# A change to a kernel

A Trainium2 kernel in raw Bass. Each change is traced through the code before it is run; then its result is given, and at the end why.

## The inputs

From the reference program:

~~~python
D_MODEL = 1024
BATCH = 1
SEQ = 512
DEPTH = 1
MLA_HEADS = 8
MLA_NOPE = 64
MLA_ROPE = 32
MLA_V = 64
MLA_Q_LORA = 512
MLA_KV_LORA = 256
DIL_HEADS = 8
DIL_HEAD_DIM = 64
DIL_PATTERNS = ((128, 1), (512, 4), (2048, 16))
DIL_WIDTH = DIL_HEADS * DIL_HEAD_DIM
MIX_WIDTH = MLA_HEADS * MLA_V + DIL_WIDTH
IN_COLS = MLA_Q_LORA + MLA_KV_LORA + MLA_ROPE + 3 * DIL_WIDTH
SPLITS = (MLA_Q_LORA,
          MLA_Q_LORA + MLA_KV_LORA,
          MLA_Q_LORA + MLA_KV_LORA + MLA_ROPE,
          MLA_Q_LORA + MLA_KV_LORA + MLA_ROPE + DIL_WIDTH,
          MLA_Q_LORA + MLA_KV_LORA + MLA_ROPE + 2 * DIL_WIDTH)
D_FF = 2816
CONV_WIDTH = 3
ROPE_THETA = 10000.0
EPS = 1e-6
Q_BLOCK = 128
NEG_INF = -1e30
N_META = 16
SSM_WIDTH = 1024
SSM_GROUP = 16
SSM_GROUPS = SSM_WIDTH // SSM_GROUP
SSM_STATE = 64
DT_MIN = 1e-3
DT_MAX = 1e-1
HGRN_WIDTH = 1024
HGRN_HEAD_DIM = 128
HGRN_HEADS = HGRN_WIDTH // HGRN_HEAD_DIM
HGRN_CHUNK = 16
_drawn_inputs = setup_inputs
def setup_inputs(seed=0):
    out = dict(first_inputs(seed))
    for name, value in second_inputs(seed + 1).items():
        if name != "x":
            out[name + "_2"] = value
    return out
def setup_inputs(seed=0):
    import zlib
    import numpy as np
    out = dict(_drawn_inputs(seed))
    spreads = {}
    factors = {'g_mix_norm': 8.0,
     'g_q_lat': 8.0,
     'g_kv_lat': 8.0,
     'g_mla_q_nope': 8.0,
     'g_mla_q_pe': 8.0,
     'g_mla_k_nope': 8.0,
     'g_mla_k_pe': 8.0,
     'g_dil_q': 8.0,
     'g_dil_k': 8.0,
     'g_ffn_norm': 2.914,
     'b_conv': 7.138,
     'mix_norm_g_2': 3.794,
     'ssm_lambda_re_2': 64.0,
     'ssm_lambda_im_2': 26.2,
     'ssm_log_dt_2': 27.784,
     'ssm_b_re_2': 36.216,
     'ssm_b_im_2': 36.768,
     'ssm_c_re_2': 37.024,
     'ssm_c_im_2': 36.824,
     'hgrn_norm_g_2': 26.353,
     'ffn_norm_g_2': 12.32,
     'conv_b_2': 25.539,
     'final_norm_g_2': 8.117}
    for name, (base, spread) in spreads.items():
        noise = np.random.default_rng([zlib.crc32(name.encode()), seed]).standard_normal(out[name].shape)
        drawn = base * np.exp(spread * noise) if base else spread * noise
        out[name] = __import__('jax').numpy.asarray(drawn.astype(out[name].dtype))
    for name, factor in factors.items():
        out[name] = (out[name] * factor).astype(out[name].dtype)
    return out
~~~

## The kernel

This version passes the check below. Parts that the changes do not touch are left out, as marked.

~~~python
from contextlib import ExitStack
import numpy as np
import concourse.bass as bass
from concourse import mybir
ALU = mybir.AluOpType
ACT = mybir.ActivationFunctionType
F32 = mybir.dt.float32
F32R = mybir.dt.float32r
I32 = mybir.dt.int32
P = 128
D = 1024
KD = D // P
META = 16
SEQ = 512
T1, T2 = SEQ, META + SEQ
HT2 = T2 // 2
QB = SEQ // P
# ... lines 18 to 28 left out
HD = 64
RD = 32
# ... lines 31 to 35 left out
UNIT = 1024
NST, NHL = 2, 4
# ... lines 38 to 55 left out
def host_constants():
    p = np.arange(P)
    ident = np.eye(P)
    ones = np.ones((P, P))
# ... lines 60 to 129 left out
        self.w_load = []
        for n, (kind, i, d) in enumerate(self.loads):
# ... lines 132 to 170 left out
def emit(nc, A, out):
    plan = make_plan()
    plan.close()
    ctx = ExitStack()
    with ctx:
        def sem(name):
            return ctx.enter_context(nc.semaphore(name))
        base = -(-nc.sbuf_base // 64) * 64
        end = nc.sbuf_usable_end
        def at(name, shape, off, dt=F32):
            n = 4 * int(np.prod(shape[1:]))
            assert base + off + n <= end, (name, base + off + n - end)
            return nc.alloc_sbuf_tensor_at(name, shape, dt, offset=base + off)
# ... lines 184 to 186 left out
        mod = at("mod", [P, 48], o + 2048)
        gsc = at("gsc", [P, 4, 8], o + 2240)
        csil = at("csil", [P, 8], o + 2368)
        small = at("small", [P, 64], o + 2400)
        o += 3072
        stage = [at(f"stage{i}", [P, UNIT], o + 4096 * i) for i in range(NST)]
        o += 4096 * NST
        whi = [at(f"whi{i}", [P, UNIT], o + 4096 * i, F32R) for i in range(NHL)]
        o += 4096 * NHL
        wlo = [at(f"wlo{i}", [P, UNIT], o + 4096 * i, F32R) for i in range(NHL)]
        o += 4096 * NHL
        xT = at("xT", [P, KD, T2], o)
        o += 4 * KD * T2
        NZU = 3
        ZUO = o
        zu = at("zu", [P, NZU, T2], o)
        o += 4 * NZU * T2
# ... lines 204 to 207 left out
        rs = at("rs", [P, T2], o)
        o += 4 * T2
        ZREG = o
        zhi = at("zhi", [P, KD, T2], o, F32R)
        zlo = at("zlo", [P, KD, T2], o + 4 * KD * T2, F32R)
        mhi = at("mhi", [P, KD, T1], ZREG, F32R)
        mlo = at("mlo", [P, KD, T1], ZREG + 16384, F32R)
        o += 8 * KD * T2
        FREE = o
# ... lines 217 to 223 stand in the diff
        prow = at("prow", [P, NBLK, P], ZREG)
        metar = at("metar", [META, D], ZREG + 8192)
        crows = at("crows", [KD, P], ZREG + 6144)
        xsq = at("xsq", [P, D], ZREG + 16384)
        diag = at("diag", [P, QB, P], ZREG + 20480)
        LAT = FREE + 38912 + 16384
        lhi = at("lhi", [P, 6, T1], LAT, F32R)
        llo = at("llo", [P, 6, T1], LAT + 12288, F32R)
        pb = at("pb", [P, 4, 2, T1], LAT)
        PT = at("PT", [P, 2, 2, T1], LAT + 16384)
        TAB = LAT + 24576
        tab = at("tab", [P, 4, T1], TAB)
        acol = [at(f"acol{i}", [P, 2, 256], TAB + 8192 + 2048 * i) for i in range(2)]
        posi = at("posi", [P, T1], TAB + 12288, I32)
        posf = at("posf", [P, T1], TAB + 14336)
        angt = at("angt", [P, 2, T1], TAB + 8192)
        asum = {g: at(f"asum{g}", [P, D], b) for g, b in ((2, TAB + 8192), (3, ZUO + 8192), (4, TAB + 8192), (5, TAB + 12288))}
        rtp = at("rtp", [P, 2, T1], TAB + 8192 + 4096)
        ring = [[at(f"ring{n}{i}", [P, D], b + 4096 * i) for i in range(RING)] for n, b in enumerate((FREE + 16384, ZUO))]
        wide_ring = ring[1] + [at(f"ring1{2 + i}", [P, D], TAB + 4096 * i) for i in range(2)]
        ghi = [at(f"ghi{i}", [P, 8, T2], FREE + 16896 * i, F32R) for i in range(2)]
        glo = [at(f"glo{i}", [P, 8, T2], FREE + 33792 + 16896 * i, F32R) for i in range(2)]
        ub = at("ub", [P, 2, 2 + T2], FREE + 67584)
        cv = at("cv", [P, 2, 2, T2], FREE + 67584 + 4256)
        R8 = 4 * KD * T2
        row = 4 * T2
        U5 = at("U5", [P, SG, NC5], FREE)
        Y5 = at("Y5", [P, SG, NC5], FREE)
        S5 = at("S5", [P, PAIRS, 2, NC5 + 1], FREE + R8)
        MC = FREE + R8 + 4 * PAIRS * 2 * (NC5 + 1)
        uD = [at(f"uD{i}", [P, LC, NC5], MC + row * i) for i in range(4)]
        WC = [at(f"WC{i}", [P, BP, 2, (LC + 1) * SH], MC + 4608 * i) for i in range(2)]
        TT = [at("TT0", [P, 2 * BP, P], MC + 9216), at("TT1", [P, 2 * BP, P], SQO)]
        tw = at("tw", [P, BP, (LC + 1) * SH], MC + 13312)
        MD = FREE + 50688
# ... lines 259 to 314 left out
        ps = ctx.enter_context(nc.psum_tensor("ps", [P, 8, 512], F32))
        def const(name, rows=P, n=P):
            return cst[0:rows, CONST[name]:CONST[name] + n]
        def col(name, k=0, rows=slice(0, P)):
            return par[rows, ROW[name] + k:ROW[name] + k + 1]
# ... lines 320 to 336 left out
        act_setup, dve_setup = sem("act_setup"), sem("dve_setup")
        ring_in = [sem(f"ring_in{i}") for i in range(RING)]
        landed = [sem(f"landed{i}") for i in range(NST)]
        hi_done, split_done = sem("hi_done"), sem("split_done")
# ... lines 341 to 347 stand in the diff
        a_link, v_link, p_link = sem("a_link"), sem("v_link"), sem("p_link")
        tab_ready, tab_done = sem("tab_ready"), sem("tab_done")
        gsq_done, gstat_mm, grs_done = sem("gsq_done"), sem("gstat_mm"), sem("grs_done")
        grot_mm, gcos_done, gsin_done, ghead_done = (sem("grot_mm"), sem("gcos_done"),
# ... lines 352 to 393 left out
        class Chain:
            def __init__(self, eng, sm):
                self.eng, self.sm, self.n, self.add = eng, sm, 0, None
            def __call__(self, ins):
                ins.then_inc(self.sm, 1)
# ... lines 399 to 451 left out
        def square(n, i):
            if n == 3:
                return sq3[:, i, :]
            T = T1 if n == 6 else T2
# ... lines 456 to 466 left out
        for name, n, t0, g, i0 in (("ql", 4, 14, -2, 0), ("kvl", 2, 12, -1, 0), ("dq", 4, 0, 0, 0), ("dk", 4, 4, 1, 0),
                                   ("qp", 2, 16, 2, 0), ("kpe", 1, 18, 2, 2), ("kn", 4, 12, 3, 0), ("qn01", 2, 8, 4, 0),
                                   ("qn23", 2, 10, 4, 2)):
            for j in range(n):
                RAW[plan.job0[name] + j] = (t0 + j, g, i0 + j)
# ... lines 472 to 474 left out
        J, U = plan.job0, plan.unit0
        SCAN_STEPS = NC5 - 2
        TS2 = [0, P, 2 * P, 3 * P, T2 - P]
        STEPS = [(kind, hp, i) for kind in ("dil", "mla") for hp in range(HEADS // 2) for i in range(QB)]
        NS = len(STEPS)
        def ring_slot(a):
            g = a // KD
# ... lines 482 to 487 stand in the diff
            c = base + 2 * (t % 4) + r
            return small[:, c:c + 1]
        FFNS = [dict(T=T1, up="w_up", down="w_down", cw="cw", cb="cb", key="b1", g2=40),
# ... lines 491 to 537 left out
        def stage_free(eng, n, i=None, step=4):
            if n < NST:
                return
            eng.wait_ge(split_done, plus(plan.loads[n - NST][1] + 1, i, step))
        def load_unit(eng, n, views):
            stage_free(eng, n)
            for part, src in views:
                eng.dma_start(part(stage[n % NST]), src).then_inc(landed[n % NST], 16)
# ... lines 546 to 552 left out
        def stream_rest(eng, n0, count, view):
# ... lines 554 to 556 left out
            with eng.Fori(0, count // 4 - 1) as i:
                for j in range(4):
                    n = n0 + j
                    eng.wait_ge(split_done, i * 4 + (plan.loads[n + 4 - NST][1] + 1))
                    src = view(i, j + 4)
                    k, c = src.shape[1], src.shape[2]
                    eng.dma_start(stage[n % NST][:, 0:k * c].rearrange("p (k c) -> p k c", k=k), src)\
                       .then_inc(landed[n % NST], 16)
        def ffn_loads(eng, f):
            up, down = kpn(A[f["up"]][0]), kpn(A[f["down"]][0])
            for kind, c, n in FFN_ORDER:
                n0 = plan.w_load[U[f["key"] + kind + str(c)]]
                if f["g2"] is None and (kind, c) == ("down", 2):
                    eng.wait_ge(marks, plan.full[J[f["key"] + "up2"] + 11])
# ... lines 571 to 581 left out
        def _(sp):
            sp.dma_start(cst[:, 0:3 * P], A["consts"][:, 0:3 * P]).then_inc(s_cst, 16)
            for t in range(QB):
                sp.dma_start(xrow[:, t, :], A["x"][0, t * P:(t + 1) * P, :]).then_inc(s_xin, 16)
# ... lines 586 to 687 left out
            sp.wait_ge(s_out, 16 * QB)
        @block.scalar
        def _(act):
            link = Chain(act, a_link)
            def split_hi(u, i=None, step=4):
                slot, value = plan.landed[plan.w_load[u]]
                act.wait_ge(landed[slot], plus(value, i, 16 * step // NST))
                if u >= NHL:
                    act.wait_ge(marks, plus(plan.free[u - NHL], i, step))
                act.activation(whi[u % NHL][:], stage[slot][:], ACT.Copy).then_inc(hi_done, 1)
            def square_tile(n, j):
# ... lines 699 to 701 left out
                T = T1 if n in (3, 6) else T2
                act.activation(square(n, 1 + j % 2 if j else 0), tok(xT, j, T), ACT.Square).then_inc(sq_done, 1)
# ... lines 704 to 715 left out
            def exp_half(n, h):
                c = half(n, h)
                act.wait_ge(rln_done, 2 * (n - 3) + h + 1)
                act.activation(rs[:, c], rs[:, c], ACT.Exp, scale=-0.5).then_inc(rs_done, 1)
            def z_half(n, h, k):
                s, u = NORMS[n], nbase[n] + KD * h + k
                act.wait_ge(zu_done, u + 1)
                act.activation(s["hi"](k)[:, half(n, h)], z_slot(n, u), ACT.Identity,
                               bias=s["shift"](k) if s["shift"] else 0.0).then_inc(zhi_done, 1)
            def norm(n):
# ... lines 726 to 731 left out
                for k in range(KD):
# ... lines 733 to 735 left out
                    elif k == 5:
# ... lines 737 to 739 left out
            act.dma_start(crows[:, :], A["c"][0].rearrange("(k p) -> k p", p=P)).then_inc(s_c, 16)
            for name, src, k in PARAMS:
                flat = A[src].rearrange("a b c -> (a b c)" if len(A[src].shape) == 3 else
                                        "a b -> (a b)" if len(A[src].shape) == 2 else "a -> a")
                v, r0, done = flat.rearrange("(r c) -> r c", c=P), ROW[name], 0
                while done < k:
                    b, p0 = divmod(r0 + done, P)
# ... lines 747 to 762 stand in the diff
                for u in plan.ahead(J[name] + j):
                    split_hi(u)
            def z_high(n, k):
                s, b = NORMS[n], nbase[n]
                act.wait_ge(zu_done, b + k + 1)
                act.activation(s["hi"](k), zu[:, (b + k) % NZU, 0:s["T"]], ACT.Identity,
                               bias=s["shift"](k) if s["shift"] else 0.0).then_inc(zhi_done, 1)
# ... lines 770 to 782 stand in the diff
            z_first(1)
            split_hi(3)
            z_first(2)
            z_first(3)
            def raw(name, j, split=True):
# ... lines 788 to 791 left out
                act.wait_ge(marks, plan.full[job])
# ... lines 793 to 801 left out
                if g < 0:
                    act.activation(HT[:, t, :], src, ACT.Copy).then_inc(emptied[job % 2], 1)
                else:
                    gain = GROUPS[g]["gain"][i]
                    act.activation(HT[:, t, :], src, ACT.Identity, scale=col(gain), bias=0.0).then_inc(emptied[job % 2], 1)
            def lat_scale(n):
                s = NORMS[n]
                act.wait_ge(stat_mm, sbase[n + 1])
                act.wait_ge(zu_done, nbase[n])
                link(act.activation(rs[:, 0:T1], ps[:, 3 + n, :], ACT.Ln, scale=1.0 / (s["K"] * P), bias=small[:, 0:1]))
                act.activation(rs[:, 0:T1], rs[:, 0:T1], ACT.Exp, scale=-0.5).then_inc(rs_done, 1)
# ... lines 813 to 818 left out
            def group_exp(g):
                n = len(GROUPS[g]["tiles"])
                act.wait_ge(gln_done, g + 1)
                act.activation(sqg[g % 2][:, 0:n, :], sqg[g % 2][:, 0:n, :], ACT.Exp, scale=-0.5).then_inc(grs_done, 1)
# ... lines 823 to 862 left out
            def value_out(name, j, V):
# ... lines 864 to 866 left out
                act.wait_ge(marks, plan.full[n])
                act.activation(V[:, j, :], acc(n, T1), ACT.Copy).then_inc(emptied[n % 2], 1)
# ... lines 869 to 881 left out
            for t in range(NS + 5):
# ... lines 883 to 886 left out
                if 3 <= t < NS + 3:
# ... lines 888 to 892 left out
                    act.activation(PT[:, q % 2, 0, 0:w], ps[:, 4, 0:w], ACT.Copy).then_inc(at_pt[0], 1)
                if t < NS:
                    exps(t, 1)
                if t >= 7 and t % QB == 3:
                    m = (t - 7) // QB
                    act.wait_ge(at_o, QB * m + QB)
                    act.activation(mhi[:, (m + 4) % 8, :], ps[:, 6 + m % 2, :], ACT.Copy).then_inc(mixhi, 1)
# ... lines 900 to 936 left out
            def up_job(f, c, job0, pair0, i, j):
                T, job = f["T"], job0 + j
                act.wait_ge(marks, plus(plan.full[job], i, 4))
# ... lines 940 to 944 left out
                act.activation(wide(ub[:, j % 2, 2:2 + T], T), acc(job, T), ACT.Copy).then_inc(emptied[job % 2], 1)
                if j % 2:
# ... lines 947 to 950 left out
                    if c == 2:
                        act.wait_ge(marks, plan.full[J[f["key"] + "down0"] + 7])
                    elif f["key"] != "b1":
                        act.wait_ge(marks, plan.full[J["b1down2"] + 7])
                    act.activation(ghi[c % 2][:, bass.ds(i * 2 + q, 1), 0:T].rearrange("p a t -> p (a t)"),
                                   cv[:, q, 1, 0:T], ACT.Copy).then_inc(ghi_done, 1)
# ... lines 957 to 974 left out
            def u_job(j):
# ... lines 976 to 979 left out
                for b in range(2):
                    ins = act.activation(uD[j % 4][:, :, b * NC5 // 2:(b + 1) * NC5 // 2],
# ... lines 982 to 998 left out
            def k_evac(b):
# ... lines 1000 to 1002 left out
                act.activation(K16[b % 2][:, :, :].rearrange("p (q r) k -> p r q k", r=2),
                               ps[0:SH, 6:8, :].rearrange("p r (q k) -> p r q k", k=P), ACT.Copy).then_inc(k_out, 1)
# ... lines 1005 to 1027 left out
            for b in range(NB5):
                act.wait_ge(y_mm, b + 1)
                act.activation(Y5[:, 8 * b:8 * b + 8, :].rearrange("p (q r) c -> p r q c", r=2),
                               ps[:, 4:6, 0:4 * NC5].rearrange("p r (q c) -> p r q c", c=NC5), ACT.Copy).then_inc(y_done, 1)
# ... lines 1032 to 1035 left out
            def gate_log(h):
                act.wait_ge(hgate_in[h // 2], 16)
                act.activation(LF[:, h, :], KH[:, h, :], ACT.Ln, scale=gsc[:, 3, h:h + 1],
                               bias=gsc[:, 2, h:h + 1]).then_inc(lf_done, 1)
            def gate_exps(h):
# ... lines 1041 to 1043 left out
                act.activation(ex[h % 2][:, :], LF[:, h, :], ACT.Exp).then_inc(ep_done, 1)
                act.wait_ge(ep_done, h + 1)
                act.activation(LF[:, h, :], LF[:, h, :], ACT.Exp, scale=-1.0).then_inc(em_done, 1)
# ... lines 1047 to 1063 left out
            def heads_out(h):
                act.wait_ge(o_mm, h + 1)
                act.activation(QH[:, h, 0:256], ps[:, 4, 0:256], ACT.Copy)
                act.activation(QH[:, h, 256:T2], ps[:, 5, 0:272], ACT.Copy).then_inc(o_done, 1)
# ... lines 1068 to 1070 left out
            for h in range(HEADS):
# ... lines 1072 to 1074 left out
                act.activation(ko[:, :, :].rearrange("p b d -> p (b d)"), ps[:, 6, :], ACT.Copy).then_inc(ko_done, 1)
# ... lines 1076 to 1082 left out
            act.wait_ge(marks, plan.full[J["gb"] + 7])
            act.wait_ge(gelu_done, KD)
            for k in range(KD):
                act.activation(zhi[:, k, :], y5[:, k, :], ACT.Copy).then_inc(yhi_done, 1)
# ... lines 1087 to 1089 left out
            def ya_high(j):
                act.wait_ge(ya_done, j + 1)
                act.activation(yahi[:, j, :], y5[:, j, :], ACT.Copy).then_inc(yahi_done, 1)
            act.wait_ge(o_mm, HEADS)
            for j in range(8):
                ahead("glu", j)
                if j % 2:
                    for h in (j - 1, j):
                        act.wait_ge(ostat_mm, h + 1)
                        act.activation(wide(KH[:, h, :], T2), ps[:, 4 + 2 * (h % 2):6 + 2 * (h % 2), 0:HT2], ACT.Ln,
                                       scale=1.0 / P, bias=small[:, 0:1]).then_inc(oln_done, 1)
                n = J["glu"] + j
                act.wait_ge(marks, plan.full[n])
# ... lines 1103 to 1109 left out
            for j in range(8):
                ahead("sp", j)
                if j == 0:
                    for h in range(HEADS):
                        act.activation(KH[:, h, :], KH[:, h, :], ACT.Exp, scale=-0.5).then_inc(ors_done, 1)
                if 2 <= j < 6:
                    for h in (2 * j - 4, 2 * j - 3):
                        act.wait_ge(og_done, h + 1)
                        act.activation(ybhi[:, h, :], QH[:, h, :], ACT.Copy).then_inc(ybhi_done, 1)
            act.wait_ge(marks, plan.full[J["glu"] + 7])
            for j in range(8):
                ahead("hp", j)
                if j:
                    act.wait_ge(mrg_done, j)
                    act.activation(zhi[:, j - 1, :], mrg[:, j - 1, :], ACT.Copy).then_inc(mrghi_done, 1)
            act.wait_ge(mrg_done, KD)
            act.activation(zhi[:, 7, :], mrg[:, 7, :], ACT.Copy).then_inc(mrghi_done, 1)
# ... lines 1127 to 1135 left out
            for h in range(2):
# ... lines 1137 to 1139 left out
                act.activation(r, r, ACT.Exp, scale=-0.5).then_inc(rs_done, 1)
                if h == 0:
                    square_last(6, 1)
                act.wait_ge(rs_done, RS0[6] + h + 1)
# ... lines 1144 to 1147 left out
        def _(pe):
            def job(n, u, lhs_rhs, T, last_i=None, i=None):
                pass
            def products(n, T, ks, w, x_hi, x_lo, fresh=None):
                last = None
                for b, t0, t1 in halves(T):
                    out = ps[:, 2 * (n % 2) + b, 0:t1 - t0]
                    for k in range(ks):
                        if fresh and b == 0:
                            pe.wait_ge(fresh[0], fresh[1] + k + 1)
                        for a, x in ((whi, x_hi), (whi, x_lo), (wlo, x_hi)):
                            last = pe.matmul(out, w(a, k), x(k, t0, t1), start=(k == 0 and a is whi and x is x_hi),
                                             stop=(k == ks - 1 and a is wlo))
                return last
            def gemm(name, j, x_hi, x_lo, T, ks=KD, i=None, fresh=None):
                n, u = J[name] + j, U[name] + j
                pe.wait_ge(split_done, plus(u + 1, i, 4))
# ... lines 1165 to 1167 left out
                    wait_emptied(pe, n, i)
                products(n, T, ks, lambda a, k: a[u % NHL][:, k * P:(k + 1) * P], x_hi, x_lo, fresh)\
                    .then_inc(marks, 1)
            def zx(part):
# ... lines 1172 to 1178 stand in the diff
                    pe.wait_ge(xt_done, k - 1)
# ... lines 1180 to 1200 stand in the diff
                wait_emptied(pe, job)
                off = META if n == 6 else 0
                for h in range(2):
                    c = job_half(n, h)
                    o = ps[:, 2 * (job % 2) + h, 0:c.stop - c.start]
                    for k in range(ks):
                        if (h, k) == (1, ks // 2):
                            half_stats(n, 0)
                        for a, x in ((whi, x_hi), (whi, x_lo), (wlo, x_hi)):
                            mm = pe.matmul(o, a[u % NHL][:, k * P:(k + 1) * P], x(k, off + c.start, off + c.stop),
                                           start=(k == 0 and a is whi and x is x_hi), stop=(k == ks - 1 and a is wlo))
# ... lines 1212 to 1237 left out
            def first_pair(n, name):
                s = NORMS[n]
                job, u = J[name], U[name]
                for j in range(2):
                    pe.wait_ge(split_done, u + j + 1)
                    wait_emptied(pe, job + j)
                for h in range(2):
                    c = half(n, h)
                    for k in range(KD):
                        pe.wait_ge(zlo_done, nbase[n] + KD * h + k + 1)
                        for j in range(2):
                            q = 2 * ((job + j) % 2)
                            o = ps[:, q, c] if n == 3 else ps[:, q + h, 0:c.stop - c.start]
                            for a, x in ((whi, zhi), (whi, zlo), (wlo, zhi)):
                                mm = pe.matmul(o, a[(u + j) % NHL][:, k * P:(k + 1) * P], x[:, k, c],
                                               start=(k == 0 and a is whi and x is zhi), stop=(k == KD - 1 and a is wlo))
# ... lines 1254 to 1267 stand in the diff
                pe.wait_ge(zlo_done, k + 1)
# ... lines 1269 to 1276 stand in the diff
                    if k == KD - 1:
                        mm.then_inc(marks, 1)
# ... lines 1279 to 1295 stand in the diff
                pe.wait_ge(ada_done, KD * (g - 1))
                if g > 2:
                    pe.wait_ge(mod_read, g - 2)
                else:
                    pe.wait_ge(gsin_done, len(ROTS))
                for k in range(KD):
                    mm = pe.matmul(ps[:, 3 if g < 4 else 7, k:k + 1], asum[g][:, k * P:(k + 1) * P], const("ones", n=1), start=True, stop=True)
                mm.then_inc(mod_mm, 1)
            def lat_stats(n):
                for k in range(NORMS[n]["K"]):
                    pe.wait_ge(sq_done, sbase[n] + k + 1)
                    pe.matmul(ps[:, 3 + n, :], const("ones"), sqg[n - 1][:, k, :], start=k == 0,
                              stop=k == NORMS[n]["K"] - 1).then_inc(stat_mm, 1)
            def tokens_out(name, units, jobs, xh, xl, ks, kw, starts=TS2, at={}):
                for j in range(jobs):
# ... lines 1311 to 1313 left out
                    for k in range(ks):
                        uu, o = (U[name] + k // kw) % NHL, (k % kw) * 512
                        if j == 0 and k % kw == 0:
                            pe.wait_ge(split_done, U[name] + k // kw + 1)
# ... lines 1318 to 1323 left out
            def group_stats(g):
                s = GROUPS[g]
                pe.wait_ge(gsq_done, TILES[g + 1])
                if g == 0:
                    pe.wait_ge(s_cst2, 16)
                    pe.wait_ge(rs_done, 3)
# ... lines 1330 to 1348 left out
            def several(name, j, ks, x):
                n, u = J[name] + j, U[name]
                pe.wait_ge(split_done, u + 1)
# ... lines 1352 to 1452 left out
            def ffn(b):
                f = FFNS[b]
                T = f["T"]
# ... lines 1456 to 1726 left out
        def _(dve):
            link = Chain(dve, v_link)
            def split_lo(u, i=None, step=4):
                dve.wait_ge(hi_done, plus(u + 1, i, step))
                dve.tensor_tensor(wlo[u % NHL][:], stage[plan.w_load[u] % NST][:], whi[u % NHL][:].bitcast(F32),
                                  ALU.subtract).then_inc(split_done, 1)
            def residual_last(n, gate):
                job = J[RES[n]] + 7
                for h in range(2):
                    if h == 0:
                        dve.wait_ge(half_mm, n - 2)
                    else:
                        dve.wait_ge(marks, plan.full[job])
# ... lines 1740 to 1742 left out
                    if gate is not None:
                        ins = dve.scalar_tensor_tensor(out=x, in0=o, scalar=mod[:, gate + 7:gate + 8], in1=x,
                                                       op0=ALU.mult, op1=ALU.add)
                    else:
                        ins = dve.tensor_tensor(x, o, x, ALU.add)
                    ins.then_inc(emptied[job % 2] if h else res_half, 1)
            def norm(n):
# ... lines 1750 to 1752 left out
                def low(h, k):
                    u, c = nbase[n] + KD * h + k, half(n, h)
                    dve.wait_ge(zhi_done, u + 1)
# ... lines 1756 to 1759 left out
                for h in range(2):
                    dve.wait_ge(rs_done, RS0[n] + h + 1)
                    for k in range(KD):
                        u, c = nbase[n] + KD * h + k, half(n, h)
                        dve.wait_ge(zlo_done, max(u - 5, nbase[n]))
                        dve.scalar_tensor_tensor(out=z_slot(n, u), in0=x_half(n, k, h), scalar=s["gain"](k),
                                                 in1=rs[:, c], op0=ALU.mult, op1=ALU.mult).then_inc(zu_done, 1)
# ... lines 1767 to 1784 left out
            def column(r, k):
                u = 4 * r + 2 * (k // 4)
                o, w, c = acol[r % 2][:, :, :], adab[:, u:u + 2, k % 4, :], csil[:, k:k + 1]
                if k % 4 == 0:
                    for v in (u, u + 1):
                        dve.wait_ge(bulk_in[v % 8], 16 * (v // 8 + 1))
                if k == 0:
                    if r >= 2:
                        dve.wait_ge(mod_mm, r - 1)
                    link(dve.tensor_scalar(o, w, c, None, ALU.mult))
                elif k < KD - 1:
                    link(dve.scalar_tensor_tensor(out=o, in0=w, scalar=c, in1=o, op0=ALU.mult, op1=ALU.add))
                else:
                    dve.scalar_tensor_tensor(out=o, in0=w, scalar=c, in1=o, op0=ALU.mult, op1=ALU.add).then_inc(acol_done, 1)
            def columns(r, k0, k1):
                for k in range(k0, k1):
                    column(r, k)
            def modulation(r):
# ... lines 1803 to 1832 stand in the diff
                s, b = NORMS[n], nbase[n]
                if b + k >= NZU:
                    dve.wait_ge(zlo_done, b + k - NZU + 1)
                dve.scalar_tensor_tensor(out=zu[:, (b + k) % NZU, 0:s["T"]], in0=s["src"](k), scalar=s["gain"](k),
                                         in1=rs[:, 0:s["T"]], op0=ALU.mult, op1=ALU.mult).then_inc(zu_done, 1)
            def z_low(n, k):
                s, b = NORMS[n], nbase[n]
                dve.wait_ge(zhi_done, b + k + 1)
                dve.scalar_tensor_tensor(out=s["lo"](k), in0=zu[:, (b + k) % NZU, 0:s["T"]],
                                         scalar=s["shift"](k) if s["shift"] else 0.0, in1=s["hi"](k).bitcast(F32),
                                         op0=ALU.add, op1=ALU.subtract).then_inc(zlo_done, 1)
            def z_low_first(k):
                dve.wait_ge(zhi_done, k + 1)
                dve.tensor_tensor(zlo[:, k, 0:T1], zu[:, k % NZU, 0:T1], zhi[:, k, 0:T1].bitcast(F32), ALU.subtract)\
                   .then_inc(zlo_done, 1)
            modulation(0)
            split_lo(0)
            split_lo(1)
            z_low_first(0)
            z_low_first(1)
            columns(1, 0, KD)
            for r in (1, 2):
                columns(r + 1, 0, 2)
                modulation(r)
# ... lines 1857 to 1871 stand in the diff
                dve.wait_ge(ring_in[a % RING], 16 * ((a - 16) // RING + 1))
                if k == 0:
                    dve.wait_ge(mod_mm, 4 if g < 4 else 5)
                    dve.tensor_scalar(asum[g][:, :], w[:, :], csil[:, k:k + 1], None, ALU.mult).then_inc(ada_done, 1)
# ... lines 1876 to 1879 left out
            def read_mod(g):
                dve.wait_ge(mod_mm, g + 3)
                dve.tensor_tensor(mod[:, KD * g:KD * g + KD], ps[:, 3 if g < 4 else 7, 0:KD],
                                  par[:, ROW["b_ada"] + KD * g:ROW["b_ada"] + KD * g + KD], ALU.add).then_inc(mod_read, 1)
            def ahead(name, j):
                for u in plan.ahead(J[name] + j):
                    split_lo(u)
            def rotated(g, p):
# ... lines 1888 to 1891 left out
                for m in range(n):
                    ins = dve.tensor_tensor(rtp[:, m, :], ps[:, 1 + 2 * m, :], tab[:, w + 1, :], ALU.mult)
                ins.then_inc(gsin_done, 1)
# ... lines 1895 to 1913 left out
            dve.wait_ge(rs_done, 2)
# ... lines 1915 to 1923 left out
            dve.wait_ge(rs_done, 3)
# ... lines 1925 to 1971 left out
            def masked(q, r):
                kind, hp, i = STEPS[q]
                w = (i + 1) * P
                scale = (HD + RD if kind == "mla" else HD) ** -0.5
# ... lines 1976 to 2008 left out
            def residual(job, T, gate, m, i, base):
                dve.wait_ge(marks, plus(plan.full[job], i, 4))
                x = xT[:, bass.ds(plus(m, i, 4), 1), META if T == T1 else 0:T2]
                x = wide(x.rearrange("p a t -> p (a t)"), T)
                if gate is not None:
                    ins = dve.scalar_tensor_tensor(out=x, in0=acc(job, T), scalar=mod[:, bass.ds(plus(gate + m, i, 4), 1)],
                                                   in1=x, op0=ALU.mult, op1=ALU.add)
                else:
                    ins = dve.tensor_tensor(x, acc(job, T), x, ALU.add)
                ins.then_inc(emptied[job % 2], 1)
# ... lines 2019 to 2239 left out
                link(dve.tensor_tensor(dtmp[:, :, :], const("ident", SH, SH).unsqueeze(1).to_broadcast(shape),
                                       Dg[:, 8 * b:8 * b + 8].unsqueeze(2).to_broadcast(shape), ALU.mult))
# ... lines 2242 to 2340 left out
            for h in range(HEADS):
# ... lines 2342 to 2359 left out
                for k in range(2):
                    ins = dve.copy_predicated(
# ... lines 2362 to 2364 left out
                ins.then_inc(sT_done, 1)
# ... lines 2366 to 2368 left out
            for k in range(KD):
                dve.wait_ge(yhi_done, k + 1)
                dve.tensor_tensor(zlo[:, k, :], y5[:, k, :], zhi[:, k, :].bitcast(F32), ALU.subtract).then_inc(ylo_done, 1)
            dve.wait_ge(ylo_done, KD)
            def ya_low(j):
                dve.wait_ge(yahi_done, j + 1)
                dve.tensor_tensor(yalo[:, j, :], y5[:, j, :], yahi[:, j, :].bitcast(F32), ALU.subtract).then_inc(yalo_done, 1)
# ... lines 2376 to 2384 left out
            for j in range(8):
# ... lines 2386 to 2401 left out
                dve.wait_ge(marks, plan.full[n])
# ... lines 2403 to 2405 left out
            def merged_low(j):
                dve.wait_ge(mrghi_done, j + 1)
                dve.tensor_tensor(zlo[:, j, :], mrg[:, j, :], zhi[:, j, :].bitcast(F32), ALU.subtract).then_inc(mrglo_done, 1)
            for j in range(8):
                ahead("hp", j)
                n, m = J["hp"] + j, KD + j
                dve.wait_ge(marks, plan.full[n])
# ... lines 2413 to 2427 left out
            for h in range(2):
# ... lines 2429 to 2433 left out
                dve.wait_ge(rs_done, RS0[6] + h + 1)
# ... lines 2435 to 2437 left out
        def _(pool):
            pool.dma_start(posi[:, :], A["positions"][0:1, :].to_broadcast([P, SEQ])).then_inc(s_pos, 16)
            pool.memset(small[:, 0:8], EPS).then_inc(pads, 1)
# ... lines 2441 to 2446 left out
            def ada_load(a):
                if a in (16, 17):
                    pool.wait_ge(mod_mm, 4)
                elif a in (24, 25):
# ... lines 2451 to 2453 left out
                elif 36 <= a < 42:
                    pool.wait_ge(ada_done, a - 19)
                    pool.wait_ge(ring_in[a % RING], 16 * ((a - 16) // RING))
                elif a >= 16 + RING:
                    pool.wait_ge(ada_done, a - 15 - RING)
# ... lines 2459 to 2473 stand in the diff
                pool.wait_ge(tab_done, 1)
                pool.tensor_tensor(HT[:, t0:t0 + n, :], HT[:, t0:t0 + n, :],
                                   tab[:, w:w + 1, :].to_broadcast([P, n, T1]), ALU.mult).then_inc(gcos_done, 1)
# ... lines 2477 to 2541 left out
            for k in range(2):
                ins = pool.memset(TT[k][:, :, :], 0.0)
            ins.then_inc(tt_zero, 1)
            for b in range(NB5):
# ... lines 2546 to 2555 left out
                pool.tensor_tensor(o, o, t, ALU.subtract).then_inc(wc_done, 1)
# ... lines 2557 to 2594 left out
            def value_rows(h, b):
# ... lines 2596 to 2598 left out
                else:
                    pool.wait_ge(dec_done, HEADS)
                    pool.wait_ge(marks, plan.full[J["i3"] + TB2 - 1])
# ... lines 2602 to 2657 left out
~~~

## The check

Each version is built for the chip and then run in the instruction-level simulator with its race detector on. The run must end, and the outputs must be finite and agree with the reference within bounds. A version can fail by a data race, a semaphore race, a deadlock, NaN or inf, wrong values, a read of memory that it has not written, or a refusal by the build. The simulator fills memory that was never written with NaN and refuses most reads of bytes that still belong to an earlier tile.

## Change 1, to the kernel above

~~~diff
--- before.py
+++ after.py
@@ -217,7 +217,6 @@
         HT = at("HT", [P, 19, T1], FREE)
         xrow = at("xrow", [P, QB, D], FREE)
         adab = at("adab", [P, NADA, 4, 256], FREE + 16384)
-        xn = at("xn", [P, KD, T1], FREE)
         Vm = at("Vm", [P, QB, 512], FREE + 38912)
         Vd = at("Vd", [P, QB, 512], FREE + 38912 + 8192)
         sqg = [at("sqg0", [P, NLN, T1], FREE + 38912 + 8192), at("sqg1", [P, NLN, T1], FREE + 38912)]
@@ -341,7 +340,7 @@
         marks = sem("marks")
         emptied = [sem(f"emptied{i}") for i in range(2)]
         ada_done, mod_mm, conv_mid = sem("ada_done"), sem("mod_mm"), sem("conv_mid")
-        prow_t = sem("prow_t")
+        start_mm = sem("start_mm")
         xt_mm, xt_done = sem("xt_mm"), sem("xt_done")
         sq_done, stat_mm, rs_done = sem("sq_done"), sem("stat_mm"), sem("rs_done")
         zu_done, zhi_done, zlo_done = sem("zu_done"), sem("zhi_done"), sem("zlo_done")
@@ -482,6 +481,9 @@
             return ring[0][a % RING] if g == 2 else wide_ring[a % 4] if g == 4 else ring[1][a % RING]
         SUM_STEPS = [t for t in range(HEADS // 2 * QB, NS) if t % QB >= 2]
         FIRST_BANK = (0, 2, 1, 3)
+        XN_AT = (2, 3, 6, 7, 8, 9, 10, 11)
+        def xn(k):
+            return ps[:, 5 + k % 3, :]
         def least(t, r):
             return small[:, 8 + 2 * (t % 4) + r:9 + 2 * (t % 4) + r]
         def total(t, r, base=16):
@@ -747,16 +749,18 @@
                     m = min(k - done, P - p0)
                     act.dma_start(prow[p0:p0 + m, b, :], v[done:done + m, :]).then_inc(s_par, 16)
                     done += m
-            act.wait_ge(prow_t, 1)
+            act.wait_ge(start_mm, 1)
             act.activation(csil[:, :], ps[:, 2, 0:KD], ACT.Silu).then_inc(act_setup, 1)
             act.wait_ge(pads, 1)
             act.wait_ge(s_xin, 16 * QB)
             for t in range(QB):
                 link(act.activation(xsq[:, :], xrow[:, t, :], ACT.Square, accum_out=small[:, 48 + t:49 + t]))
             link(act.activation(small[:, 52:56], small[:, 48:52], ACT.Ln, scale=1.0 / D, bias=small[:, 0:1]))
-            act.activation(small[:, 56:60], small[:, 52:56], ACT.Exp, scale=-0.5).then_inc(act_setup, 1)
-            act.wait_ge(prow_t, 2)
-            act.activation(rs[:, 0:T1], ps[:, 3, :], ACT.Copy).then_inc(rs_done, 1)
+            act.activation(small[:, 56:60], small[:, 52:56], ACT.Exp, scale=-0.5).then_inc(rs_done, 1)
+            for k in range(4, KD):
+                act.wait_ge(xt_done, 4)
+                act.wait_ge(xt_mm, k + 1)
+                act.activation(xT[:, k, META:T2], ps[:, 5 + k % 2, :], ACT.Copy).then_inc(xt_done, 1)
             split_hi(0)
             split_hi(1)
             def ahead(name, j):
@@ -770,13 +774,13 @@
             def z_first(r):
                 act.wait_ge(dve_setup, 4 + r)
                 for k in (2 * r, 2 * r + 1):
-                    act.wait_ge(zu_done, k + 1)
+                    act.wait_ge(start_mm, XN_AT[k])
                     if k < 6:
                         if k >= NZU:
                             act.wait_ge(zlo_done, k - NZU + 1)
-                        act.activation(zu[:, k % NZU, 0:T1], xn[:, k, :], ACT.Identity, scale=gsc[:, 0, k:k + 1],
+                        act.activation(zu[:, k % NZU, 0:T1], xn(k), ACT.Identity, scale=gsc[:, 0, k:k + 1],
                                        bias=mod[:, k:k + 1])
-                    act.activation(zhi[:, k, 0:T1], xn[:, k, :], ACT.Identity, scale=gsc[:, 0, k:k + 1],
+                    act.activation(zhi[:, k, 0:T1], xn(k), ACT.Identity, scale=gsc[:, 0, k:k + 1],
                                    bias=mod[:, k:k + 1]).then_inc(zhi_done, 1)
             z_first(0)
             split_hi(2)
@@ -1172,7 +1176,7 @@
                 return lambda k, a, b: part[:, k, a:b]
             pe.wait_ge(s_cst, 16)
             pe.wait_ge(s_c, 16)
-            pe.transpose(ps[:, 2, 0:KD], crows[:, :], const("ident", KD, KD)).then_inc(prow_t, 1)
+            pe.transpose(ps[:, 2, 0:KD], crows[:, :], const("ident", KD, KD)).then_inc(start_mm, 1)
             pe.wait_ge(s_xin, 16 * QB)
             for k in range(KD):
                 if k >= 2:
@@ -1180,21 +1184,30 @@
                 for t in range(QB):
                     mm = pe.transpose(ps[:, 5 + k % 2, t * P:(t + 1) * P], xrow[:, t, k * P:(k + 1) * P], const("ident"))
                 mm.then_inc(xt_mm, 1)
+            def scaled_turn(k):
+                if k == 2:
+                    pe.wait_ge(dve_setup, 3)
+                elif k > 2:
+                    pe.wait_ge(zhi_done, k - 2)
+                for t in range(QB):
+                    mm = pe.matmul(ps[:, 5 + k % 3, t * P:(t + 1) * P], xrow[:, t, k * P:(k + 1) * P], diag[:, t, :],
+                                   start=True, stop=True)
+                mm.then_inc(start_mm, 1)
             pe.wait_ge(dve_setup, 1)
-            for t in range(QB):
-                mm = pe.matmul(ps[:, 3, t * P:(t + 1) * P], const("ones"), diag[:, t, :], start=True, stop=True)
-            mm.then_inc(prow_t, 1)
+            pe.wait_ge(xt_done, KD)
+            scaled_turn(0)
+            scaled_turn(1)
             pe.wait_ge(s_par, 16 * n_par)
             pe.wait_ge(s_par2, 16 * n_par2)
             for b in range(NBLK):
                 r = min(P, NROWS - b * P)
                 mm = pe.transpose(ps[:, 1, b * P:b * P + r], prow[0:r, b, :], const("ident", r, r))
-            mm.then_inc(prow_t, 1)
+            mm.then_inc(start_mm, 1)
             pe.wait_ge(s_meta, 16)
             for k in range(KD):
                 mm = pe.transpose(ps[:, 7, k * META:(k + 1) * META], metar[:, k * P:(k + 1) * P],
                                   const("ident", META, META))
-            mm.then_inc(prow_t, 1)
+            mm.then_inc(start_mm, 1)
             def last_job(n, x_hi, x_lo, ks, between=None, behind=None):
                 job, u = J[RES[n]] + 7, U[RES[n]] + 7
                 pe.wait_ge(split_done, u + 1)
@@ -1254,14 +1267,13 @@
                             if (h, k) == (1, KD - 1):
                                 mm.then_inc(marks, 1)
             def block_sums(r):
-                if r in (1, 2):
-                    pe.wait_ge(xt_done, KD)
-                if r == 3:
-                    pe.wait_ge(dve_setup, 3)
+                if r:
+                    pe.wait_ge(dve_setup, 3 + r)
                 pe.wait_ge(acol_done, r + 1)
                 for i in range(2):
                     for kind in range(2):
-                        mm = pe.matmul(ps[:, 4 + r, 2 * i + kind:2 * i + kind + 1], acol[r % 2][:, kind, i * P:(i + 1) * P],
+                        c = 4 * r + 2 * i + kind
+                        mm = pe.matmul(ps[:, 4, c:c + 1], acol[r % 2][:, kind, i * P:(i + 1) * P],
                                        const("ones", n=1), start=True, stop=True)
                 mm.then_inc(mod_mm, 1)
             def first_products(k, jobs):
@@ -1269,8 +1281,6 @@
                 for j in jobs:
                     if k == 0:
                         pe.wait_ge(split_done, j + 1)
-                        if j == 3:
-                            pe.wait_ge(rs_done, 1)
                     for a, x in ((whi, zhi), (whi, zlo), (wlo, zhi)):
                         mm = pe.matmul(ps[:, FIRST_BANK[j], :], a[j][:, k * P:(k + 1) * P], x[:, k, 0:T1],
                                        start=(k == 0 and a is whi and x is zhi), stop=(k == KD - 1 and a is wlo))
@@ -1279,17 +1289,25 @@
             block_sums(0)
             first_products(0, (0, 1))
             first_products(1, (0, 1))
+            scaled_turn(2)
+            scaled_turn(3)
             block_sums(1)
             first_products(0, (2,))
             first_products(1, (2,))
+            scaled_turn(4)
+            scaled_turn(5)
             block_sums(2)
             first_products(2, (0, 1, 2))
             first_products(3, (0, 1, 2))
+            scaled_turn(6)
+            scaled_turn(7)
+            block_sums(3)
+            first_products(4, (0, 1, 2))
+            first_products(5, (0, 1, 2))
             for k in range(4):
                 first_products(k, (3,))
-            block_sums(3)
-            for k in range(4, KD):
-                first_products(k, (0, 1, 2))
+            first_products(6, (0, 1, 2))
+            first_products(7, (0, 1, 2))
             for k in range(4, KD):
                 first_products(k, (3,))
             def ada_sums(g):
@@ -1803,30 +1821,29 @@
                 dve.wait_ge(mod_mm, r + 1)
                 for i in range(2):
                     k = 2 * r + i
-                    link(dve.scalar_tensor_tensor(out=gsc[:, 0, k:k + 1], in0=ps[:, 4 + r, 2 * i:2 * i + 1],
+                    link(dve.scalar_tensor_tensor(out=gsc[:, 0, k:k + 1], in0=ps[:, 4, 4 * r + 2 * i:4 * r + 2 * i + 1],
                                                   scalar=mod[:, 8 + k:9 + k], in1=col("g_mix", k), op0=ALU.add, op1=ALU.mult))
-                    ins = dve.tensor_tensor(mod[:, k:k + 1], ps[:, 4 + r, 2 * i + 1:2 * i + 2], col("b_ada", k), ALU.add)
+                    ins = dve.tensor_tensor(mod[:, k:k + 1], ps[:, 4, 4 * r + 2 * i + 1:4 * r + 2 * i + 2], col("b_ada", k), ALU.add)
                     if i == 0:
                         link(ins)
                     else:
                         ins.then_inc(dve_setup, 1)
             dve.wait_ge(act_setup, 1)
-            for k in range(KD):
+            for k in range(4):
                 dve.wait_ge(xt_mm, k + 1)
                 dve.tensor_copy(xT[:, k, META:T2], ps[:, 5 + k % 2, :]).then_inc(xt_done, 1)
-                if k in (2, 4, 6):
-                    column(0, k // 2 - 1)
+            columns(0, 0, 3)
             dve.wait_ge(s_cst, 16)
-            dve.wait_ge(act_setup, 2)
+            dve.wait_ge(rs_done, 1)
             for t in range(QB):
                 ins = dve.tensor_scalar(diag[:, t, :], const("ident"), small[:, 56 + t:57 + t], None, ALU.mult)
             ins.then_inc(dve_setup, 1)
             columns(0, 3, KD)
-            dve.wait_ge(prow_t, 3)
+            dve.wait_ge(start_mm, 4)
             dve.tensor_copy(par[:, 0:NROWS], ps[:, 1, 0:NROWS]).then_inc(dve_setup, 1)
             dve.wait_ge(dve_setup, 2)
             link(dve.tensor_scalar(mod[:, 8:16], par[:, ROW["b_ada"] + 8:ROW["b_ada"] + 16], 1.0, None, ALU.add))
-            dve.wait_ge(prow_t, 4)
+            dve.wait_ge(start_mm, 5)
             dve.tensor_copy(xT[:, :, 0:META], ps[:, 7, 0:KD * META].rearrange("p (k t) -> p k t", k=KD))\
                .then_inc(dve_setup, 1)
             def z_unit(n, k):
@@ -1857,15 +1874,15 @@
                 columns(r + 1, 2, KD)
                 z_low_first(2 * r)
                 z_low_first(2 * r + 1)
+                split_lo(r + 1)
             modulation(3)
             dve.wait_ge(dve_setup, 7)
             for k in (6, 7):
-                dve.wait_ge(zu_done, k + 1)
+                dve.wait_ge(start_mm, XN_AT[k])
                 dve.wait_ge(zlo_done, k - NZU + 1)
-                link(dve.tensor_scalar(zu[:, k % NZU, 0:T1], xn[:, k, :], gsc[:, 0, k:k + 1], mod[:, k:k + 1], ALU.mult, ALU.add))
+                link(dve.tensor_scalar(zu[:, k % NZU, 0:T1], xn(k), gsc[:, 0, k:k + 1], mod[:, k:k + 1], ALU.mult, ALU.add))
             z_low_first(6)
             z_low_first(7)
-            dve.wait_ge(split_done, 4)
             def ada(a):
                 g, k = divmod(a, KD)
                 w = ring_slot(a)
@@ -2459,15 +2476,6 @@
                 g, k = divmod(a, KD)
                 pool.dma_start(ring_slot(a)[:, :], w_ada[:, k, g * D:(g + 1) * D])\
                     .then_inc(ring_in[a % RING], 16)
-            pool.wait_ge(xt_done, KD)
-            pool.wait_ge(rs_done, 1)
-            for k in range(KD):
-                pool.tensor_tensor(xn[:, k, :], xT[:, k, META:T2], rs[:, 0:T1], ALU.mult).then_inc(zu_done, 1)
-            for u in (2, 3):
-                pool.wait_ge(hi_done, u + 1)
-                pool.wait_ge(split_done, u)
-                pool.tensor_tensor(wlo[u][:], stage[plan.w_load[u] % NST][:], whi[u][:].bitcast(F32), ALU.subtract)\
-                    .then_inc(split_done, 1)
             def cosines(g, p):
                 t0, n, w = piece(g, p)
                 pool.wait_ge(grot_mm, ROTS.index((g, p)) + 1)
~~~

### Trace

1. Hunks in diff order:
 - The SBUF tile `xn` at FREE is dropped; `prow_t` becomes `start_mm`.
 - `XN_AT` and `xn(k) = ps[:, 5 + k % 3, :]` are added.
 - ACT counts the inverse norm on `rs_done`, drops the `rs` copy from bank 3, and evacuates `xT` for k = 4..7.
 - `z_first` waits on `start_mm` and reads PSUM.
 - PE gains `scaled_turn(k)`, which multiplies `xrow` by `diag` into banks 5, 6, 7. The ones-by-diag matmul goes.
 - `block_sums` uses bank 4, columns 4r..4r+3, with new waits. The product order changes.
 - DVE evacuates k = 0..3, reads the new columns, waits on `start_mm`, takes over `split_lo(2)` and `split_lo(3)`, and reads `xn(6)`, `xn(7)` from PSUM.
 - Pool loses the `xn` products and the splits of units 2 and 3.

2. Do two engines incrementing `xt_done` confuse a wait? DVE posts 1..4. ACT waits `xt_done` 4 before its first increment, so values 5..8 are ACT's alone. PE for k = 4 needs 3, for k = 5 needs 4, for k = 6 needs 5 (ACT's read of bank 5), and for k = 7 needs 6. ACT's k = 4 needs `xt_mm` 5, which PE can reach. No cycle and no mixed wait appears.

3. `start_mm` values: 1 is the `crows` transpose, 2 turn 0, 3 turn 1, 4 parameters, 5 meta, 6 and 7 turns 2 and 3, 8 and 9 turns 4 and 5, 10 and 11 turns 6 and 7. `XN_AT` = (2, 3, 6, 7, 8, 9, 10, 11) agrees. DVE waits 4 for `par` and 5 for the meta copy, also in agreement. All increments come from PE, whose matmuls complete in program order by the Trainium skill's TensorE page.

4. `rs_done` 1 was the `rs` copy and is now the Exp that writes `small[:, 56:60]`. DVE waits for 1 before forming `diag`. The total is unchanged, so the later waits for 2 and 3 keep their numbering. `act_setup` is now posted once, and the printed DVE wait asks for 1.

5. Bank reuse for turns. Turn 0 writes bank 5 and turn 1 bank 6 after `xt_done` 8. Turn 2 writes bank 7, where the meta transposes stood, after `dve_setup` 3, the meta evacuation (1 diag, 2 par, 3 meta). Turn 3 writes bank 5 after `zhi_done` 1, and ACT's `zu` and `zhi` reads of `xn(0)` precede that. Turn 7 writes bank 6 after `zhi_done` 5, when `xn(4)` has been read. These WARs close.

6. Bank 4 sharing: `block_sums(1)` waits `dve_setup` 4, the last read of `modulation(0)`; r = 2 waits 5 and r = 3 waits 6. PE therefore does not write while DVE reads the earlier columns.

7. Is there a deadlock with split 2 moved to DVE? PE issues turns 2 and 3, then `block_sums(1)`, then job 2's product, which needs `split_done` 3. DVE runs `modulation(1)`, columns, `z_low_first(2)`, `z_low_first(3)` and `split_lo(2)`. ACT's `z_first(1)` needs `dve_setup` 5 and `start_mm` 6 and 7, all issued before that PE wait. For r = 2, turns 4 and 5 precede `block_sums(2)`, and `split_lo(3)` precedes job 3's use. The last trip, turns 6 and 7 then `block_sums(3)`, needs `zhi_done` 4 and 5; these are posted with `zhi` 3 and 4, which follow `dve_setup` 5 and 6, whose `block_sums(1)` and `block_sums(2)` are already issued. The order runs through.

8. Who owns the `diag` bytes, now that turns read them until k = 7? `diag` is `[P, QB, P]` at ZREG + 20480: 4 × 128 × 4 = 2048 bytes, covering 20480..22528. `zhi` takes 4 × 8 × 528 = 16896 bytes, so `zlo` begins at ZREG + 16896 with a 2112-byte row. `zlo[:, 1, 0:T1]` covers 19008..21056. `zlo[:, 2, 0:T1]` covers 21120..23168. Both overlap `diag`.

9. Does a wait keep the overwrite after the last turn? DVE's `z_low_first(1)` waits only `zhi_done` 2, which follows `start_mm` 3, that is, turns 0 and 1. PE then runs `first_products(1, (0, 1))`, whose `pe.wait_ge(zlo_done, k + 1)` demands `zlo_done` 2, and only afterwards `scaled_turn(2)`. So the overwrite is complete before turn 2 on every schedule. Nothing printed rewrites `diag`.

10. Contents then read: `diag[:, 0, :]` (20480..20992) is wholly `zlo` of k = 1, and the first 16 columns of `diag[:, 1, :]` (up to 21056) are too. Turn 2 computes, for tokens 0..127, a dense mix of `xrow` with small rounding remainders instead of each token times its inverse norm. Turn 3 does the same. The values are finite and initialised.

11. Is this also a race? `zlo` 2 is written after `zhi_done` 3, hence after `dve_setup` 5, `mod_mm` 2 and turns 2 and 3. Turn 4 follows job 2's `split_done` 3 wait, and DVE posts that after `z_low_first(2)`. The overlap is ordered both ways. Turns 4..7 then see `diag` blocks 1 to 3 replaced as well: 21120..22528 holds `zlo` 2. From k = 4 all four token blocks are affected, leaving only the 16-column gap 21056..21120 intact.

12. `xrow` at FREE remains live through turn 7. The old Pool overwrite is gone, and `HT` evacuations wait for a job's `marks`, posted at k = 7 after turn 7. This access closes.

13. For k = 6 and 7, DVE forms `zu` from bank 5 or 6 while ACT forms `zhi` from the same bank. Both wait for `dve_setup` 7 and the same `start_mm` value; DVE's wait on `zhi_done` comes only in the later `z_low_first`. The Trainium skill's PSUM page counts concurrent reads by ScalarE and VectorE of one bank and quadrant as a collision. Whether they overlap depends on timing, and both are reads, so a detector of ordinary hazards could let them through.

14. Forecast: the `diag` overwrite is certain on every schedule and corrupts normalised activations for feature tiles 2..7, which feed all the first projections. It should end in finite, wrong outputs. The unordered reads of step 13 are the rival, reported as a bank conflict if the checker counts reads against reads.

Verdict before the run: it gives wrong values (chance of passing: 4 in 100).

### Result

The version read memory that it had not written, or went out of bounds.

~~~text
RuntimeError: Attempt to read data for sbuf tensor diag_84 (id: 41) accessed memory that's potentially conflicting with
  - zlo_70 (line 183, 
~~~

## Trying a fix

Steps 8 to 10 found it: `diag_84` is read after `zlo_70` took its bytes; the message is cut there. `diag` needs bytes untouched until turn 7: row 7 of `zlo`, at 16896 + 7 × 2112 = 31680, is written only after `zhi_done` 8. Step 13 and lost `zu_done` counts are mended too.

~~~diff
--- before.py
+++ after.py
@@ -225,5 +225,5 @@
         crows = at("crows", [KD, P], ZREG + 6144)
         xsq = at("xsq", [P, D], ZREG + 16384)
-        diag = at("diag", [P, QB, P], ZREG + 20480)
+        diag = at("diag", [P, QB, P], ZREG + 31680)
         LAT = FREE + 38912 + 16384
         lhi = at("lhi", [P, 6, T1], LAT, F32R)
@@ -780,5 +780,5 @@
                             act.wait_ge(zlo_done, k - NZU + 1)
                         act.activation(zu[:, k % NZU, 0:T1], xn(k), ACT.Identity, scale=gsc[:, 0, k:k + 1],
-                                       bias=mod[:, k:k + 1])
+                                       bias=mod[:, k:k + 1]).then_inc(zu_done, 1)
                     act.activation(zhi[:, k, 0:T1], xn(k), ACT.Identity, scale=gsc[:, 0, k:k + 1],
                                    bias=mod[:, k:k + 1]).then_inc(zhi_done, 1)
@@ -1879,7 +1879,9 @@
             dve.wait_ge(dve_setup, 7)
             for k in (6, 7):
-                dve.wait_ge(start_mm, XN_AT[k])
+                dve.wait_ge(zhi_done, k + 1)
                 dve.wait_ge(zlo_done, k - NZU + 1)
-                link(dve.tensor_scalar(zu[:, k % NZU, 0:T1], xn(k), gsc[:, 0, k:k + 1], mod[:, k:k + 1], ALU.mult, ALU.add))
+                dve.tensor_scalar(zu[:, k % NZU, 0:T1], xn(k), gsc[:, 0, k:k + 1], mod[:, k:k + 1], ALU.mult, ALU.add)\
+                   .then_inc(zu_done, 1)
+                dve.wait_ge(zu_done, k + 1)
             z_low_first(6)
             z_low_first(7)
~~~

`zhi_done` 8 follows `start_mm` 11, so `zlo` row 7 cannot overtake turn 7, and row 6 ends at 31616. The change dropped Pool's eight `zu_done` posts; `lat_scale(1)` likely needs 8, so ACT now posts six and DVE two. DVE's reads of banks 5 and 6 follow ACT's through `zhi_done`, without a cycle. The main risks are a left-out alias of the new bytes and a left-out count. Chance of passing: 80 in 100.

The patched version passed the check.

The run confirms the patch as a whole, not on a chip; no hunk ran alone. Moving `diag` cures the overwrite. DVE's wait for `zhi_done` `k + 1` orders its read of each bank behind ACT's, and so gives up the freedom to form `zu` for tiles 6 and 7 before ACT's read. That `lat_scale(1)` needs eight `zu_done` posts was inferred through the left-out `nbase`; no run showed a hang.

## Why change 1 failed

The rule that decides the case is the check's own: most reads of bytes that another tile has taken are refused, however well the two accesses are ordered. Before the change, `diag` was read only by the ones matmul into bank 3, which posted `prow_t` 2. ACT's copy into `rs`, Pool's products and every `zlo` write came after it, so the shared bytes were free by then.

A chip would be harmed too. For tokens 0 to 143, turn 2 would multiply `xrow` by `zlo` remainders in place of the diagonal.

The trace in hindsight. Steps 8 to 11 found the overwrite, its bytes and its order. Step 14 went wrong: "It should end in finite, wrong outputs". It assumed the simulator would let the read through, though the check says it "refuses most reads of bytes that still belong to an earlier tile". Step 10's "initialised" answers the NaN question, not that of ownership.

No step counted `zu_done`. The removed Pool loop posted it eight times and no printed line of the failing version replaces that, while `act.wait_ge(zu_done, nbase[n])` in `lat_scale` remains. In the printed lines `nbase` also indexes `zhi_done` and `zlo_done`, which still count eight. A later hang is therefore likely, though no run showed it.

Step 13's double read of `xn(6)` and `xn(7)` is real: the Trainium skill's PSUM page counts ScalarE against VectorE reads as a collision. Whether the detector would have reported them was not tested.

To carry over. When a change makes a start-up tile in overlaid SBUF live longer, compare its byte range with every tile written between its own first write and its new last read; after an overwrite by another tile, even an ordered one, the simulator still refuses most reads. When a block is removed, recount each semaphore it incremented.
